# A change to a kernel

A Trainium2 kernel in raw Bass. Each change is traced through the code before it is run; then its result is given, and at the end why.

## The inputs

From the reference program:

~~~python
D_MODEL = 2048
BATCH = 1
SEQ = 256
DEPTH = 1
DEC_BATCH = 8
DEC_SEQ = 16
PAST_LEN = 256
CHUNK = 64
D_POOL = D_MODEL // 4
POOL_WINDOWS = (2, 4, 8, 16)
N_POOL_GROUPS = len(POOL_WINDOWS)
POOL_GROUP = D_POOL // N_POOL_GROUPS
POOL_HIST = max(POOL_WINDOWS) - 1
D_ATTN = D_MODEL - D_POOL
HEAD_DIM = 64
V_DIM = 2 * HEAD_DIM
N_HEADS = D_ATTN // V_DIM
ROT_DIM = HEAD_DIM // 4
ROPE_THETA = 500000.0
Q_BLOCK = 128
D_IN = D_POOL + 3 * D_ATTN
PEER_HEADS = 8
N_KEYS = 128
N_EXPERTS = N_KEYS * N_KEYS
D_KEY = 256
D_HALF = D_KEY // 2
PEER_TOPK = 16
PEER_BLOCK = 128
EPS = 1e-6
kernel_name = "hybrid_pool_diffattn_peer_stream_step"
_drawn_inputs = setup_inputs
def setup_inputs(seed: int = 0) -> dict:
    key = jax.random.key(seed)
    ks = jax.random.split(key, 24)
    f32 = jnp.float32
    nrm = lambda k, shp: jax.random.normal(k, shp, f32)
    return {
        "x_prompt": nrm(ks[0], (BATCH, SEQ, D_MODEL)),
        "x_sample": nrm(ks[1], (DEC_BATCH, DEC_SEQ, D_MODEL)),
        "cache_k": nrm(ks[2], (DEPTH, DEC_BATCH, PAST_LEN, N_HEADS, 2, HEAD_DIM)),
        "cache_v": nrm(ks[3], (DEPTH, DEC_BATCH, PAST_LEN, N_HEADS, V_DIM)),
        "state_pool": nrm(ks[4], (DEPTH, DEC_BATCH, POOL_HIST, D_POOL)),
        "norm1_g": 1.0 + 0.02 * nrm(ks[5], (DEPTH, D_MODEL)),
        "w_in": nrm(ks[6], (DEPTH, D_MODEL, D_IN)) * D_MODEL ** -0.5,
        "w_pool": nrm(ks[7], (DEPTH, N_POOL_GROUPS, POOL_GROUP, POOL_GROUP)) * POOL_GROUP ** -0.5,
        "pool_scale": 1.0 + 0.02 * nrm(ks[8], (DEPTH, D_POOL)),
        "q_norm_g": 1.0 + 0.02 * nrm(ks[9], (DEPTH, HEAD_DIM)),
        "k_norm_g": 1.0 + 0.02 * nrm(ks[10], (DEPTH, HEAD_DIM)),
        "lambda_q1": 0.1 * nrm(ks[11], (DEPTH, HEAD_DIM)),
        "lambda_k1": 0.1 * nrm(ks[12], (DEPTH, HEAD_DIM)),
        "lambda_q2": 0.1 * nrm(ks[13], (DEPTH, HEAD_DIM)),
        "lambda_k2": 0.1 * nrm(ks[14], (DEPTH, HEAD_DIM)),
        "subln_g": 1.0 + 0.02 * nrm(ks[15], (DEPTH, V_DIM)),
        "w_out": nrm(ks[16], (DEPTH, D_MODEL, D_MODEL)) * D_MODEL ** -0.5,
        "norm2_g": 1.0 + 0.02 * nrm(ks[17], (DEPTH, D_MODEL)),
        "w_pq": nrm(ks[18], (DEPTH, D_MODEL, PEER_HEADS * D_KEY)) * D_MODEL ** -0.5,
        "sub_keys": nrm(ks[19], (DEPTH, 2, N_KEYS, D_HALF)) * D_HALF ** -0.5,
        "u_tab": nrm(ks[20], (DEPTH, N_EXPERTS, D_MODEL)) * D_MODEL ** -0.5,
        "v_tab": nrm(ks[21], (DEPTH, N_EXPERTS, D_MODEL)) * PEER_HEADS ** -0.5,
    }
def setup_inputs(seed=0):
    import zlib
    import numpy as np
    out = dict(_drawn_inputs(seed))
    spreads = {}
    factors = {'pool_scale': 50.08, 'q_norm_g': 2.983, 'subln_g': 36.058, 'norm2_g': 19.117}
    for name, (base, spread) in spreads.items():
        noise = np.random.default_rng([zlib.crc32(name.encode()), seed]).standard_normal(out[name].shape)
        drawn = base * np.exp(spread * noise) if base else spread * noise
        out[name] = __import__('jax').numpy.asarray(drawn.astype(out[name].dtype))
    for name, factor in factors.items():
        out[name] = (out[name] * factor).astype(out[name].dtype)
    return out
~~~

## The kernel

This version passes the check below. Parts that the changes do not touch are left out, as marked.

~~~python
import math
from contextlib import ExitStack
import numpy as np
import concourse.bass as bass
from concourse import mybir
P = 128
D = 2048
KC = D // P
SEQ, DEC_B, DEC_S, PAST = 256, 8, 16, 256
NT = (SEQ + DEC_B * DEC_S) // P
T = NT * P
DPOOL, DATT, HEADS, HD, VD = 512, 1536, 12, 64, 128
# ... lines 13 to 16 left out
PH, TOPK, NKEY = 8, 16, 128
# ... lines 18 to 21 left out
W = 512
# ... lines 23 to 42 left out
TU = SEQ
DOTS = PH * TOPK
LAST_DOT = 124
NUB = 5
UR = 4
# ... lines 48 to 51 left out
    i = m - SECOND
    return (1, i // 2) if i >= 0 and i % 2 == 0 and i < 2 * N_PARTS else None
def quarter_place(q):
    return q if q < SAMPLE_PLACE else q + 1
def tile_place(t):
    return SAMPLE_PLACE if t == NT - 1 else QUARTERS + 1
def dots_after(m):
    return min(DOTS, max(m + 1 - DOTS_FROM, 0) * DOTS // (LAST_DOT - DOTS_FROM))
TD = SEQ
N_SCATTER = TD // P * PH * TOPK
SLOTS = PH * TOPK
# ... lines 63 to 68 stand in the diff
C_ID, C_IOTA, C_ROPE, C_PM, C_SM, C_SEL, C_CV, C_INV = 0, 128, 256, 304, 368, 608, 736, 738
C_AD = C_INV + 64
C_END = C_AD + 6
def constants():
    c = np.zeros((P, C_END), np.float32)
    c[:, C_ID:C_ID + P] = np.eye(P, dtype=np.float32)
    c[:, C_IOTA:C_IOTA + P] = np.arange(P, dtype=np.float32)
    inv = np.float32(500000.0) ** (-np.arange(0, 16, 2, dtype=np.float32) / np.float32(16))
    pos = np.concatenate([np.arange(SEQ), PAST + np.arange(P) % DEC_S]).astype(np.float32)
    ang = (pos[:, None] * inv[None, :].astype(np.float32)).astype(np.float32)
    rope = np.stack([np.cos(ang), np.sin(ang)], 1).astype(np.float32)
    c[:, C_ROPE:C_PM] = rope.reshape(NT, P, 16).transpose(1, 0, 2).reshape(P, 48)
    c[0:64, C_PM:C_SM] = NEG
    c[:, C_SM:C_SEL] = NEG
    c[:, C_SM + 112:C_SM + 128] = 0.0
    for h in range(HG):
        for m in range(2):
            for q in range(DEC_S):
                c[32 * h + 16 * m + q, C_SEL + 32 * h + q] = 1.0
            c[32 * h + 16 * m:32 * h + 16 * m + 16, C_CV + m] = 1.0
    for g in range(4):
        w = 2 ** (g + 1)
# ... lines 91 to 97 stand in the diff
    ALU, ACT, AX = mybir.AluOpType, mybir.ActivationFunctionType, mybir.AxisListType
    ds = bass.ds
    ctx = ExitStack()
    with ctx:
        ctx.enter_context(nc.allow_non_contiguous_dma(reason="small vectors"))
        KB = 1024
        base = (nc.sbuf_base + 63) // 64 * 64
        arena = ctx.enter_context(nc.sbuf_tensor("arena", [P, 207 * 256], F32, align_bytes=64))
        def at(name, kb, shape, dt=F32):
            return nc.alloc_sbuf_tensor_at(name, shape, dt, offset=base + int(kb * KB))
        xTh = at("xT_hi", 0, [P, KC, T], F32R)
        xTl = at("xT_lo", 24, [P, KC, T], F32R)
        ringH = at("ring_hi", 48, [P, 2, D], F32R)
        ringL = at("ring_lo", 64, [P, 2, D], F32R)
        raw = at("raw", 80, [P, 2, D])
# ... lines 113 to 115 left out
        MX, WK = 101.5, 149.5
        mixTh = at("mixT_hi", MX, [P, KC, T], F32R)
        mixTl = at("mixT_lo", MX + 24, [P, KC, T], F32R)
# ... lines 119 to 140 left out
        lin = at("lambda_in", MX + 6, [P, 384])
        xin = at("x_tiles", WK, [P, NT, D])
        gbc = at("norm_gain", WK + 24, [P, D])
        junk = at("squares", WK + 32, [P, D])
# ... lines 145 to 152 left out
        pP = at("p_prompt", MX, [P, 2, 2, 256])
        Wp = at("w_prompt", MX + 4, [P, 256])
        WTp = at("wT_prompt", MX + 5, [P, 2, P])
        qkT = at("qkT_prompt", MX + 24, [P, 2, 512])
# ... lines 157 to 167 left out
        ptok = at("pool_tok", 0, [P, NT, W])
        hist = at("pool_hist", WK + 42, [P, W])
        wpl = at("w_pool", WK + 44, [P, 4, P])
        hh = at("h", WK, [P, NT, D])
        scores = at("scores", MX, [P, NT, D])
# ... lines 173 to 177 left out
        rootB = at("roots", WK + 56.5, [P, SEQ])
# ... lines 179 to 183 left out
        ti = at("top_index", WK + 51, [P, NT, 16, 16], U32)
        tf = at("top_index_f", WK + 54, [P, 16, 16])
        bv = at("best", WK + 55, [P, PH, 16])
        bi = at("best_index", WK + 40, [P, PH, 16], U32)
        bhl = at("best_hl", WK + 40.5, [P, 2, PH, 16], U32)
        bhf = at("best_hl_f", WK + 55.5, [P, 2, PH, 16])
        route = at("route", MX + 43, [P, NT, 3, PH * TOPK])
        routeU = at("route_place", MX + 43, [P, NT, 3, PH * TOPK], U32)
        bst = prm[:, 424:440].rearrange("p (a h) -> p a h", a=2)
        rawu = [at("u_raw0", MX + 24, [P, D])[:, :], at("u_raw1", MX + 32, [P, D])[:, :], raw[:, 0, :], raw[:, 1, :]]
# ... lines 194 to 200 stand in the diff
        zero = at("zeros", WK + 56.5, [P, TD])
        gt = at("g_tile", MX, [P, 2, 2, TD])
        at_ = at("a_tile", MX + 4, [P, 2, 2, TD])
        wt = at("w_tile", MX + 8, [P, 2, 2, TD])
        wth = at("w_hi", MX + 12, [P, 2, 2, TD], F32R)
        wtl = at("w_lo", MX + 16, [P, 2, 2, TD], F32R)
        vraw = [at("v_raw0", WK + 32, [P, D])[:, :], at("v_raw1", WK + 40, [P, D])[:, :],
# ... lines 208 to 221 stand in the diff
            return names[n]
        S_const, small_in = sem("s_const"), sem("small_in")
        x_in = [sem(f"x_in{i}") for i in range(NT)]
        g_in1, g_in2 = sem("gain1_in"), sem("gain2_in")
        raw_ready = [sem("raw_ready0"), sem("raw_ready1")]
        hi_done, lo_done, split_used = sem("hi_done"), sem("lo_done"), sem("split_used")
        n_sq, n_rt, n_ready, tr_ready, tr_hi, tr_free = (sem(x) for x in "n_sq n_rt n_ready tr_ready tr_hi tr_free".split())
        gain_turn, gain_ev = sem("gain_turned"), sem("gain_ready")
        dg_ready, root_bc, root_ev, u_scaled = (sem(x) for x in "dg_ready root_bc root_ev u_scaled".split())
        lam_a, lam_b, lam_c = sem("lam_sums"), sem("lam_exp"), sem("lam_ready")
# ... lines 232 to 235 left out
        p_tr, p_qkT, p_S, p_mx, p_exp, p_W, p_WT, p_WTe, p_o, p_oe = (sem("p_" + x) for x in "tr qkT S mx exp W WT WTe o oe".split())
# ... lines 237 to 243 left out
        key_in, key_tr, key_ev, qT_rdy, qT_ev, sc_rdy, sc_ev = (sem(x) for x in "key_in key_tr key_ev qT_rdy qT_ev sc_rdy sc_ev".split())
        best_rdy, best_exp, rt_ready = (sem(x) for x in "best_rdy best_exp rt_ready".split())
        g_zero, g_scat = sem("g_zeroed"), sem("g_scattered")
        u_in = [sem(f"u_in{i}") for i in range(UR)]
        u_turn, u_hi_done, u_lo_done, u_used, gelu_done = (sem(x) for x in "u_turn u_hi u_lo u_used gelu_done".split())
        a_store = [sem("a_store0"), sem("a_store1")]
        ag_in = [sem("ag_in0"), sem("ag_in1")]
        v_in = [sem(f"v_in{i}") for i in range(VS)]
        row_in = [sem(f"row_in{i}") for i in range(NVB)]
        row_used = sem("row_used")
        x_row, x_bank = sem("x_row_ready"), sem("x_bank_ready")
        urow_in = [sem(f"urow_in{i}") for i in range(NUB)]
        dot_done, dot_gelu = sem("dot_done"), sem("dot_gelu")
# ... lines 257 to 270 left out
        def _(sp):
            def load(n, slot, parts, free):
                sp.wait_ge(free[0], free[1])
                for dst, src in parts:
                    sp.dma_start(dst, src).then_inc(raw_ready[slot], 16)
            def weight_step(n, slot, w, kq, cols):
                load(n, slot, [(raw[:, slot, k * W:(k + 1) * W], w[(kq * KQ + k) * P:(kq * KQ + k + 1) * P, cols])
                               for k in range(KQ)], (lo_done, n + 1))
            with sp.Fori(0, NG) as g:
                for s in range(12):
                    if s == 1:
                        sp.wait_ge(x_in[NT - 1], 16)
                    blk, kq = divmod(s, 4)
                    weight_step(g * 12 + s, s % 2, I["w_in"][0], kq, ds(g * GW + DPOOL + blk * DATT, W))
            for kq in range(4):
                weight_step(BASE_POOL + kq, kq % 2, I["w_in"][0], kq, ds(0, W))
            for nb in range(4):
                for i, kq in enumerate(W_OUT_ORDER):
                    weight_step(nb * 4 + (BASE_WOUT + i), i % 2, I["w_out"][0], kq, slice(nb * W, (nb + 1) * W))
            with sp.Fori(0, 4) as nb:
                for kq in range(4):
                    weight_step(nb * 4 + (BASE_WPQ + kq), kq % 2, I["w_pq"][0], kq, ds(nb * W, W))
            def u_load(m, slot):
                sp.dma_start(rawu[slot], I["u_turned"][ds(m, 1), :, :].rearrange("o p d -> p (o d)")).then_inc(u_in[slot], 16)
            sp.wait_ge(split_used, BASE_WPQ + 2)
            u_load(0, 0)
            u_load(1, 1)
            for m in range(2):
                sp.wait_ge(lo_done, BASE_U + m + 1)
                u_load(2 + m, 2 + m)
            with sp.Fori(1, P // UR) as it:
                for q in range(UR):
                    sp.wait_ge(u_used, it * UR + (q + 1 - UR))
                    u_load(it * UR + q, q)
# ... lines 305 to 317 stand in the diff
            sp.wait_ge(u_used, P - 3)
            v_weights(2, 2)
# ... lines 320 to 327 stand in the diff
                    v_routes(it * 2 + par, par)
                    for q in range(2):
                        s = 2 * par + q
                        sp.wait_ge(lo_done, it * VS + (s + BASE_V - 1))
                        v_weights(it * VS + s, s)
            sp.wait_ge(row_used, SLOTS)
            sp.dma_start(y_rows[NT - 1], hh[:, NT - 1, :]).then_inc(y_out, 16)
            for t in range(NT - 1):
                for half in range(2):
                    sp.wait_ge(y_done, 4 * t + 2 * half + 2)
                    cols = slice(half * 2 * W, (half + 1) * 2 * W)
                    sp.dma_start(y_rows[t][:, cols], hh[:, t, cols]).then_inc(y_out, 16)
            sp.wait_ge(y_out, 16 * (1 + 2 * (NT - 1)))
            sp.wait_ge(kv_stored, NG * 96)
            sp.wait_ge(pool_out, 16 * 9)
        @block.gpsimd
        def _(pool):
# ... lines 345 to 347 left out
            for m, nme in enumerate(("q_norm_g", "k_norm_g")):
# ... lines 349 to 351 left out
            for m, nme in enumerate(("lambda_q1", "lambda_k1", "lambda_q2", "lambda_k2")):
# ... lines 353 to 358 left out
            with pool.Fori(0, NG) as g:
                def k_load(b):
                    loop_wait(s_kt, g * 8 + (b + 1))
                    kv = I["cache_k"][0, b].rearrange("(c p) h m e -> p c (h m e)", p=P)
                    pool.dma_start(kc[:, b % 2, :, :], kv[:, :, ds(g * GW, GW)]).then_inc(kc_in[b % 2], 16)
                k_load(0)
                for b in range(DEC_B):
# ... lines 366 to 370 left out
                    pool.dma_start(vc[:, j, :, :], vv[:, :, ds(g * GW, GW)]).then_inc(vc_in[j], 16)
                    if b == 1:
# ... lines 373 to 376 left out
                        ks = O["k_sample"][0].rearrange("b s h m e -> (b s) (h m e)")
                        vv = O["v_sample"][0].rearrange("b s h e -> (b s) (h e)")
                        for t in range(2):
                            pool.dma_start(kp[t * P:(t + 1) * P, ds(g * GW, GW)], qk[:, 1, t, :]).then_inc(kv_stored, 16)
                            pool.dma_start(vp[t * P:(t + 1) * P, ds(g * GW, GW)], vs[:, t, :]).then_inc(kv_stored, 16)
                        pool.dma_start(ks[:, ds(g * GW, GW)], qk[:, 1, 2, :]).then_inc(kv_stored, 16)
                        pool.dma_start(vv[:, ds(g * GW, GW)], vs[:, 2, :]).then_inc(kv_stored, 16)
            pool.wait_ge(proj_free, 3 + 30)
            pool.dma_start(O["pool_prompt"][0, 0], ptok[P - HIST:P, 1, :]).then_inc(pool_out, 16)
            for b in range(DEC_B):
# ... lines 387 to 396 stand in the diff
                pool.indirect_dma_start(
                    out=urow[i % NUB][:, :], out_offset=None, in_=I["u_tab"][0],
                    in_offset=bass.IndirectOffsetOnAxis(ap=routeU[:, NT - 1, 1, i:i + 1], axis=0)).then_inc(urow_in[i % NUB], 16)
            def scatter(t, j):
                pool.indirect_dma_start(
                    out=places, out_offset=bass.IndirectOffsetOnAxis(ap=routeU[:, t, 2, j:j + 1], axis=0),
                    in_=route[:, t, 0, j:j + 1], in_offset=None, compute_op=ALU.add).then_inc(g_scat, 16)
            gathered = 0
            for j in range(SLOTS):
                if j % (2 * TOPK) == 0:
# ... lines 407 to 419 left out
            for j in range(SLOTS):
                if gathered < DOTS and j % 3 < 2:
                    gather_dot(gathered)
                    gathered += 1
                if j % TOPK == 0:
                    pool.wait_ge(g_scat, 16 * (SLOTS + j))
                scatter(1, j)
            while gathered < DOTS:
                gather_dot(gathered)
                gathered += 1
            rows = I["v_tab"][0]
            def gather_row(k):
                if k >= NVB:
                    pool.wait_ge(row_used, k - NVB + 1)
# ... lines 434 to 443 stand in the diff
            A = nc.scalar.activation
            for one in (p_oe, s_kTe, s_exp, s_we, s_oe):
                act.sem_inc(one, 1)
            xp = [I["x_prompt"][0, 0:P, :], I["x_prompt"][0, P:2 * P, :], I["x_sample"].rearrange("b s d -> (b s) d")]
            act.dma_start(cst[:, :], I["cst"]).then_inc(S_const, 16)
            act.dma_start(grow[0:KC, :], I["norm1_g"].rearrange("o (k c) -> (o k) c", c=P)).then_inc(g_in1, 16)
            act.dma_start(grow[KC:2 * KC, :], I["norm2_g"].rearrange("o (k c) -> (o k) c", c=P)).then_inc(g_in1, 16)
            def split_hi(n, slot, src=None):
                if src is None:
                    act.wait_ge(raw_ready[slot], n * 32 + (64 - 32 * (slot % 2)))
                act.wait_ge(split_used, n + 1)
                A(ringH[:, slot, :], raw[:, slot, :], ACT.Copy).then_inc(hi_done, 1)
            def x_hi(p, k):
                act.wait_ge(tr_ready, p * KC + k + 1)
                A(xTh[:, k, :], bank[4 + k % 4][:, 0:T], ACT.Copy, scale=gT[:, p * KC + k:p * KC + k + 1]).then_inc(tr_hi, 1)
# ... lines 459 to 461 left out
            def roots():
                A(rtx, ssx, ACT.Sqrt, scale=1.0 / D, bias=epsv).then_inc(n_rt, 1)
# ... lines 464 to 466 left out
            A(gT, bank[3][:, 0:2 * KC], ACT.Copy).then_inc(gain_ev, 1)
# ... lines 468 to 480 left out
            with act.Fori(0, NG) as g:
                def evac_block(blk, tiles=range(NT)):
                    dst = qk[:, blk, :, :] if blk < 2 else vs[:, :, :]
                    for t in tiles:
                        wait_block(act, t, g * 3 + blk, g * 12 + (4 * blk + 3))
                        act.wait_ge(n_ready, 1)
                        A(dst[:, t, :], bank[t][:, :], ACT.Copy, scale=rrx[:, t:t + 1]).then_inc(proj_free, 1)
# ... lines 488 to 497 left out
                def p_evac(h):
                    act.wait_ge(p_tr, g * 4 + (h + 1))
                    A(qkT[:, h % 2, :], bank[0][:, :], ACT.Copy).then_inc(p_qkT, 1)
# ... lines 501 to 508 left out
                def p_wev(m):
                    nkt = m % 2 + 1
                    act.wait_ge(p_WT, g * 8 + (m + 2))
                    A(WTp[:, 0:nkt, :].rearrange("p a b -> p (a b)"), bank[3][:, 0:nkt * P], ACT.Copy).then_inc(p_WTe, 1)
                def p_oev(m):
                    act.wait_ge(p_o, g * 8 + (m + 1))
                    A(oall[:, m, :], bank[3][:, 0:P], ACT.Copy).then_inc(p_oe, 1)
                def s_kev(b):
                    act.wait_ge(s_kt, g * 8 + (b + 3))
                    for i in range(2):
                        last = A(kTc[:, b % 2, 2 * i:2 * i + 2, :].rearrange("p h k -> p (h k)"), bank[4 + i][:, :], ACT.Copy)
# ... lines 520 to 524 left out
                A(qTs[:, :, :].rearrange("p h t -> p (h t)"), bank[6][:, :], ACT.Copy).then_inc(sTe, 1)
                A(kTn[:, :, :].rearrange("p h t -> p (h t)"), bank[7][:, :], ACT.Copy).then_inc(sTe, 1)
# ... lines 527 to 530 left out
                for b in range(DEC_B):
# ... lines 532 to 541 left out
                    A(wTs[:, :, :].rearrange("p a b -> p (a b)"), bank[7][:, 0:384], ACT.Copy).then_inc(s_we, 1)
# ... lines 543 to 551 left out
                    A(oall[:, 8 + b, :], bank[7][:, 0:P], ACT.Copy).then_inc(s_oe, 1)
                act.wait_ge(s_oe, g * 8 + 9)
                act.wait_ge(p_oe, g * 8 + 9)
                A(sq[:, 0:D], oall[:, :, :].rearrange("p a b -> p (a b)"), ACT.Square).then_inc(o_sq, 1)
# ... lines 556 to 558 left out
                for i in range(4):
                    act.wait_ge(o_t, g * 4 + (i + 1))
                    if i < 2:
                        A(mixTh[:, ds(g * 4 + (4 + 2 * i), 2), 0:SEQ], bank[3 + i][:, :].rearrange("p (h t) -> p h t", h=2),
                          ACT.Copy, scale=subg).then_inc(o_hi, 1)
                    else:
                        for b in range(4):
                            c0 = SEQ + 16 * (4 * (i - 2) + b)
                            last = A(mixTh[:, ds(g * 4 + 4, 4), c0:c0 + 16],
                                     bank[3 + i][:, b * P:(b + 1) * P].rearrange("p (h t) -> p h t", h=4)[:, :, 0:16],
                                     ACT.Copy, scale=subg)
# ... lines 570 to 576 left out
            for t in range(NT):
                wait_block(act, t, 9, BASE_POOL + 3)
                A(ptok[:, t, :], bank[t][:, :], ACT.Copy, scale=rrx[:, t:t + 1]).then_inc(proj_free, 1)
            for t in range(NT):
                act.dma_start(hh[:, t, :], xp[t]).then_inc(h_in, 16)
            act.dma_start(gbc[:, :], I["norm2_g"].broadcast_to([P, D])).then_inc(g_in2, 16)
            split_hi(BASE_WOUT + 1, 1)
            act.wait_ge(pl_zero, 1)
            for gg in range(4):
                act.wait_ge(pl_tr, gg + 1)
                A(ub[:, gg, 16:272], bank[3 + gg][:, 0:256], ACT.Copy)
                A(ub[:, gg, 272:528].rearrange("p (b s) -> p b s", b=8)[:, :, 16:32],
                  bank[3 + gg][:, 256:384].rearrange("p (b s) -> p b s", b=8), ACT.Copy).then_inc(pl_up, 1)
            act.wait_ge(pl_tr, 5)
            for gg in range(4):
                last = A(ub[:, gg, 272:528].rearrange("p (b s) -> p b s", b=8)[:, :, 1:16],
                         bank[7][:, gg * 120:(gg + 1) * 120].rearrange("p (b s) -> p b s", b=8), ACT.Copy)
# ... lines 594 to 596 left out
            for gg in range(4):
                act.wait_ge(pl_mm, gg + 1)
                A(mixTh[:, gg, :], bank[3 + gg][:, 0:T], ACT.Copy, scale=pscale[:, gg:gg + 1]).then_inc(pl_hi, 1)
# ... lines 600 to 605 left out
            def score_evac(nb):
                for t in range(NT):
                    act.wait_ge(sc_rdy, nb * 3 + t + 1)
                    act.wait_ge(n_ready, 2)
                    A(scores[:, t, nb * W:(nb + 1) * W], bank[4 + t][:, :], ACT.Copy, scale=rrx[:, t:t + 1]).then_inc(sc_ev, 1)
            def q_evac(nb):
                for sub in range(4):
# ... lines 613 to 616 left out
                    A(qTk[:, sub, :], bank[sub][:, 0:T], ACT.Copy).then_inc(qT_ev, 1)
            def u_hi(m):
                act.wait_ge(u_in[m % UR], 16 * (m // UR) + 16)
                if m >= UR:
                    act.wait_ge(u_used, m - UR + 1)
                else:
                    act.wait_ge(split_used, BASE_U + 1 + m // 2)
                A(uH[m % UR], rawu[m % UR].rearrange("p (b e) -> p b e", e=P), ACT.Copy).then_inc(u_hi_done, 1)
            for s in range(16):
# ... lines 626 to 634 left out
                if s == 3:
                    act.wait_ge(key_tr, 1)
                    A(keyT[:, :, :].rearrange("p c k -> p (c k)"), bank[7][:, 0:256], ACT.Copy).then_inc(key_ev, 1)
                if s == 4:
                    act.wait_ge(root_bc, 1)
                    act.wait_ge(g_zero, 16 * (P // 8))
                    A(rootB[:, :], bank[7][:, 256:512], ACT.Copy).then_inc(root_ev, 1)
                if s % 4 == 0 and s:
                    q_evac(s // 4 - 1)
                if s % 4 == 1 and s > 1:
                    score_evac(s // 4 - 1)
                for quarter, part in QUARTER_IN_PQ.get(s - 1, ()):
                    if part == 2:
                        act.wait_ge(best_rdy, quarter + 1)
                        A(bv[:, 2 * quarter:2 * quarter + 2, :], bv[:, 2 * quarter:2 * quarter + 2, :], ACT.Exp).then_inc(best_exp, 1)
            for m in range(2):
                u_hi(m)
# ... lines 652 to 664 stand in the diff
                for quarter, part in QUARTER_IN_U.get(m - 1, ()):
                    if part == 2:
# ... lines 667 to 677 stand in the diff
            def w_hi(j, par):
                act.wait_ge(w_mult, j + 1)
# ... lines 680 to 694 stand in the diff
            with act.Fori(1, P // VS) as it:
                for s in range(VS):
                    act.wait_ge(split_used, it * VS + (s + BASE_V - 1))
                    v_hi(it * VS + s, s, it)
                    if s % 2 == 0:
                        act.wait_ge(split_used, it * VS + (s + BASE_V))
                        w_hi(it * 2 + s // 2, s // 2)
        @block.vector
        def _(dve):
            V = nc.vector
            def drain():
                dve.drain()
            def refined_rsqrt(r, root, total, tmp, n):
                V.reciprocal(r, root)
                V.tensor_scalar(total, total, 1.0 / n, EPS, ALU.mult, ALU.add)
# ... lines 710 to 714 left out
                V.tensor_scalar(tmp, tmp, -0.5, 1.5, ALU.mult, ALU.add)
# ... lines 716 to 720 left out
            dve.sem_inc(u_scaled, UR)
# ... lines 722 to 729 left out
            def row_roots(p):
                dve.wait_ge(n_rt, p + 1)
                refined_rsqrt(rrx, rtx, ssx, nwt[:, 0:NT], D)
# ... lines 733 to 746 left out
            V.tensor_reduce(lamin[:, 0:2], lin[:, 256:384].rearrange("p (m e) -> p m e", m=2), AX.X, ALU.add).then_inc(lam_a, 1)
# ... lines 748 to 750 left out
            V.tensor_scalar(lamv, lamv, LAM_INIT, None, ALU.add)
# ... lines 752 to 756 left out
            with dve.Fori(0, NG) as g:
                rope = cst[:, C_ROPE:C_PM].rearrange("p (t c e) -> p t c e", t=NT, c=2)
                tmp = sq[:, 0:4 * 192].rearrange("p (k t h e) -> p k t h e", k=4, t=NT, h=8)
                for s in range(SPLIT, 12):
# ... lines 761 to 763 left out
                    if s in (5, 9):
                        dve.wait_ge(q_sq, g * 2 + (m + 1))
                        V.tensor_reduce(ss48[:, c24], sq[:, m * 3 * GW:(m + 1) * 3 * GW].rearrange("p (a e) -> p a e", e=HD),
                                        AX.X, ALU.add).then_inc(q_ss, 1)
# ... lines 768 to 775 left out
                    elif s in (7, 11):
# ... lines 777 to 780 left out
                        for k, (a, b) in enumerate(((x1, cos), (x2, sin), (x2, cos), (x1, sin))):
# ... lines 782 to 784 left out
                        V.tensor_tensor(qh[:, :, :, 8:16], tmp[:, 2], tmp[:, 3], ALU.add).then_inc(qk_ready, 1)
                pm = cst[:, C_PM:C_SM]
                def p_max(m):
# ... lines 788 to 791 left out
                    V.tensor_tensor(s2[:, :, nk - 64:nk], s2[:, :, nk - 64:nk], pm.unsqueeze(1).broadcast_to([P, 2, 64]), ALU.add)
# ... lines 793 to 813 left out
                def s_max(b):
                    dve.wait_ge(s_S, g * 8 + (b + 2))
                    V.tensor_tensor(bank[6][:, 256:384], bank[6][:, 256:384], cst[:, C_SM + 112 - 16 * b:C_SM + 240 - 16 * b], ALU.add)
# ... lines 817 to 843 left out
                V.tensor_reduce(so16, sq[:, 0:D].rearrange("p (a e) -> p a e", e=VD), AX.X, ALU.add).then_inc(o_ss, 1)
# ... lines 845 to 850 left out
                for i in range(4):
                    dve.wait_ge(o_hi, g * 4 + (i + 1))
                    if i < 2:
                        mh = mixTh[:, ds(g * 4 + (4 + 2 * i), 2), 0:SEQ]
                        ml = mixTl[:, ds(g * 4 + (4 + 2 * i), 2), 0:SEQ]
                        V.scalar_tensor_tensor(out=ml, in0=bank[3 + i][:, :].rearrange("p (h t) -> p h t", h=2), scalar=subg,
                                               in1=mh.bitcast(F32), op0=ALU.mult, op1=ALU.subtract).then_inc(o_lo, 1)
                    else:
                        for b in range(4):
                            c0 = SEQ + 16 * (4 * (i - 2) + b)
                            last = V.scalar_tensor_tensor(
                                out=mixTl[:, ds(g * 4 + 4, 4), c0:c0 + 16],
                                in0=bank[3 + i][:, b * P:(b + 1) * P].rearrange("p (h t) -> p h t", h=4)[:, :, 0:16], scalar=subg,
                                in1=mixTh[:, ds(g * 4 + 4, 4), c0:c0 + 16].bitcast(F32), op0=ALU.mult, op1=ALU.subtract)
# ... lines 865 to 873 left out
            for g in range(4):
                lo_c = 2 * w - 1
                V.tensor_tensor(dsts[g][:, g:4, lo_c:UP], src[:, g:4, lo_c:UP], src[:, g:4, lo_c - w:UP - w], ALU.add)
# ... lines 877 to 897 left out
            def add_residual(nb, tiles=range(NT)):
                for t in tiles:
                    wait_block(dve, t, 10 + nb, BASE_WOUT + 4 * nb + 3)
                    hs = hh[:, t, nb * W:(nb + 1) * W]
                    V.tensor_tensor(hs, bank[t][:, :], hs, ALU.add).then_inc(h_done, 1)
# ... lines 903 to 910 left out
            def sweep(n):
                nb, step = divmod(n, N_SWEEPS)
                dve.wait_ge(sc_ev, 3 * nb + 3)
# ... lines 914 to 927 left out
            def route_index(t, c, part):
# ... lines 929 to 933 left out
                else:
                    V.tensor_reduce(route[:, t:t + 1, 1 + c, :].rearrange("p o (h k) -> p (o h) k", h=PH), eqb[:, :, :, :], AX.X, ALU.add)
            def routing_part(t, j):
                if j == 0:
                    V.tensor_copy(tf[:, :, :], ti[:, t, :, :])
                    V.tensor_tensor(cand[:, :, :].rearrange("p h (a b) -> p h a b", a=TOPK), tvh[:, t, :, 0, :].unsqueeze(3).broadcast_to(full),
                                    tvh[:, t, :, 1:2, :].broadcast_to(full), ALU.add)
# ... lines 941 to 951 left out
                elif j == 6:
                    V.tensor_copy(bst[:, 0, :], bv[:, :, 0])
                    V.tensor_scalar(bhl[:, 0], bi[:, :, :], 4, None, ALU.logical_shift_right)
                    V.tensor_scalar(bhl[:, 1], bi[:, :, :], 15, None, ALU.bitwise_and)
                    drain()
                    V.tensor_tensor(bv[:, :, :], bv[:, :, :], bst[:, 0, :].unsqueeze(2).broadcast_to([P, PH, TOPK]), ALU.subtract).then_inc(best_rdy, 1)
                    V.tensor_copy(bhf[:, :, :, :], bhl[:, :, :, :])
                elif j < 12:
                    route_index(t, (j - 7) // 3, (j - 7) % 3)
                else:
                    route_index(t, 1, 2)
                    dve.wait_ge(best_exp, tile_place(t) + 1)
                    V.tensor_reduce(bst[:, 0, :], bv[:, :, :], AX.X, ALU.add)
                    drain()
                    V.reciprocal(bst[:, 1, :], bst[:, 0, :])
                    drain()
                    V.tensor_tensor(route[:, t:t + 1, 0, :].rearrange("p o (h k) -> p (o h) k", h=PH), bv[:, :, :],
                                    bst[:, 1, :].unsqueeze(2).broadcast_to([P, PH, TOPK]), ALU.mult)
# ... lines 970 to 976 stand in the diff
                    V.tensor_scalar(routeU[:, t:t + 1, 2, :].rearrange("p o x -> p (o x)"), place, cst[:, C_AD + NT + t:C_AD + NT + t + 1],
                                    cst[:, C_AD + t:C_AD + t + 1], ALU.mult, ALU.add).then_inc(rt_ready, 1)
                drain()
            few = [P, 2, TOPK, TOPK]
            def routing_quarter(nb, j):
                heads, places, pair = slice(2 * nb, 2 * nb + 2), slice(32 * nb, 32 * nb + 32), (2 * nb, 2 * nb + 1)
                k = slice(0, 8) if j == 0 else slice(8, 16)
                if j == 0:
                    V.tensor_copy(tf[:, 4 * nb:4 * nb + 4, :], ti[:, 0, 4 * nb:4 * nb + 4, :])
                    V.tensor_tensor(cand4[:, :, :].rearrange("p h (a b) -> p h a b", a=TOPK),
                                    tvh[:, 0, heads, 0, :].unsqueeze(3).broadcast_to(few),
                                    tvh[:, 0, heads, 1:2, :].broadcast_to(few), ALU.add)
                    drain()
                elif j == 1:
                    for i, h in enumerate(pair):
                        V.match_replace(cand4[:, i, :], bv[:, h, 0:8], cand4[:, i, :], NEG)
                    drain()
                if j < 2:
                    for i, h in enumerate(pair):
                        V.max(bv[:, h, k], cand4[:, i, :])
                    drain()
                    for i, h in enumerate(pair):
                        V.max_index(bi[:, h, k], bv[:, h, k], cand4[:, i, :])
                elif j == 2:
                    V.tensor_copy(bst[:, 0, heads], bv[:, heads, 0])
                    V.tensor_scalar(bhl[:, 0, heads], bi[:, heads, :], 4, None, ALU.logical_shift_right)
                    V.tensor_scalar(bhl[:, 1, heads], bi[:, heads, :], 15, None, ALU.bitwise_and)
                    drain()
                    V.tensor_tensor(bv[:, heads, :], bv[:, heads, :], bst[:, 0, heads].unsqueeze(2).broadcast_to([P, 2, TOPK]),
                                    ALU.subtract).then_inc(best_rdy, 1)
                    V.tensor_copy(bhf[:, :, heads, :], bhl[:, :, heads, :])
                elif j < 5:
                    c = j - 3
                    V.tensor_tensor(eq4[:, :, :, :], bhf[:, c, heads].unsqueeze(3).broadcast_to(few),
                                    cst[:, C_IOTA:C_IOTA + 16].unsqueeze(1).unsqueeze(1).broadcast_to(few), ALU.is_equal)
                    drain()
                    V.tensor_tensor(eq4[:, :, :, :], eq4[:, :, :, :], tfh[:, heads, c:c + 1, :].broadcast_to(few), ALU.mult)
                    drain()
                    V.tensor_reduce(route[:, 0:1, 1 + c, places].rearrange("p o (h k) -> p (o h) k", h=2), eq4[:, :, :, :], AX.X, ALU.add)
                else:
                    dve.wait_ge(best_exp, quarter_place(nb) + 1)
                    V.tensor_reduce(bst[:, 0, heads], bv[:, heads, :], AX.X, ALU.add)
                    drain()
                    V.reciprocal(bst[:, 1, heads], bst[:, 0, heads])
                    drain()
                    V.tensor_tensor(route[:, 0:1, 0, places].rearrange("p o (h k) -> p (o h) k", h=2), bv[:, heads, :],
                                    bst[:, 1, heads].unsqueeze(2).broadcast_to([P, 2, TOPK]), ALU.mult)
# ... lines 1024 to 1030 stand in the diff
                drain()
            def u_lo(m):
                dve.wait_ge(u_hi_done, m + 1)
                V.tensor_tensor(uL[m % UR].rearrange("p (b e) -> p b e", e=P), rawu[m % UR].rearrange("p (b e) -> p b e", e=P),
                                uH[m % UR].bitcast(F32), ALU.subtract).then_inc(u_lo_done, 1)
            for s in range(16):
                split_lo(BASE_WPQ + s, s % 2)
                if s == 0:
                    add_residual(3)
                    V.memset(ones[:, :], 1.0)
                if s == 1:
# ... lines 1042 to 1046 left out
                    last.then_inc(dg_ready, 1)
                if s == 2:
                    dve.wait_ge(g_in2, 16)
                    V.scalar_tensor_tensor(out=xrow[:, :], in0=hh[:, NT - 1, :], scalar=rrx[:, NT - 1:NT], in1=gbc[:, :],
                                           op0=ALU.mult, op1=ALU.mult).then_inc(x_row, 1)
                    drain()
                for i, n in enumerate(SWEEPS_AT.get(s, ())):
                    sweep(n)
                    if s == 15:
                        u_lo(i)
                for quarter, part in QUARTER_IN_PQ.get(s, ()):
# ... lines 1058 to 1071 stand in the diff
            sweep(3 * N_SWEEPS - 1)
            dots = 0
            for m in range(P):
                if m >= 2:
                    u_lo(m)
                if m < N_SWEEPS:
                    sweep(3 * N_SWEEPS + m)
                for quarter, part in QUARTER_IN_U.get(m, ()):
                    routing_quarter(quarter, part)
                if tile_part(m):
                    routing_part(*tile_part(m))
# ... lines 1083 to 1085 left out
                if m >= UR - 1:
                    scaled(m - (UR - 1))
            def w_product(j):
                dve.wait_ge(ag_in[j % 2], 32 * (j // 2 + 1))
                V.tensor_tensor(wt[:, j % 2, :, :], at_[:, j % 2, :, :], gt[:, j % 2, :, :], ALU.mult).then_inc(w_mult, 1)
# ... lines 1091 to 1093 left out
            def add_row(k):
# ... lines 1095 to 1098 left out
                dve.wait_ge(row_in[k % NVB], 16 * (k // NVB + 1))
# ... lines 1100 to 1102 left out
                V.scalar_tensor_tensor(out=acc, in0=vrow[k % NVB][:, :], scalar=wval[:, k:k + 1], in1=acc,
                                       op0=ALU.mult, op1=ALU.add).then_inc(row_used, 1)
# ... lines 1105 to 1114 left out
            for m in range(P):
# ... lines 1116 to 1122 left out
                while added < min(SLOTS, SLOTS * (m + 1 - LAG) // (P - LAG - 2)):
                    add_row(added)
                    added += 1
            for t in range(NT - 1):
                for c in range(4):
                    dve.wait_ge(acc_done, 4 * t + c + 1)
                    ysl = hh[:, t, c * W:(c + 1) * W]
                    V.tensor_tensor(ysl, bank[4 * t + c][:, :], ysl, ALU.add).then_inc(y_done, 1)
        @block.tensor
        def _(pe):
# ... lines 1133 to 1151 left out
            def weight_tile(n, slot, kq, t, xh, xl, free, order=(0, 1, 2, 3), turned=None):
# ... lines 1153 to 1157 left out
                for k in range(KQ):
                    c = slice(k * W, (k + 1) * W)
# ... lines 1160 to 1327 left out
            def key_scores(nb):
                pe.wait_ge(qT_ev, nb * 4 + 4)
                pe.wait_ge(key_ev, 1)
                if nb:
                    pe.wait_ge(sc_ev, nb * 3)
# ... lines 1333 to 1337 left out
            for nb in range(4):
                for kq in range(4):
# ... lines 1340 to 1344 left out
                    for sub in subs:
# ... lines 1346 to 1349 left out
                        for k in range(KQ):
                            c = slice(k * W + sub * P, k * W + (sub + 1) * P)
# ... lines 1352 to 1375 left out
            def u_step(m, q):
                pe.wait_ge(u_scaled, m + 1)
                pe.wait_ge(u_lo_done, m + 1)
                for b in range(KC):
                    c = slice(b * P, (b + 1) * P)
                    last = three(bank[q][:, 0:TU], uH[q][:, b, :], uL[q][:, c], xTh[:, b, 0:TU], xTl[:, b, 0:TU], b == 0, b == KC - 1)
                last.then_inc(u_used, 1)
            with pe.Fori(0, P // UR) as it:
                for q in range(UR):
                    u_step(it * UR + q, q)
            def v_step(m, par, q, s, begin=False, end=False):
                pe.wait_ge(lo_done, m + (BASE_V + 3))
                for t in range(TD // P):
                    for c in range(4):
                        cs = slice(c * W, (c + 1) * W)
                        ts = slice(t * P, (t + 1) * P)
                        last = three(bank[4 * t + c][:, :], wth[:, par, q, ts], wtl[:, par, q, ts],
# ... lines 1393 to 1397 left out
            pe.wait_ge(u_scaled, P + UR)
# ... lines 1399 to 1412 left out
OUTS = [("y_prompt", (1, SEQ, D)), ("y_sample", (DEC_B, DEC_S, D)), ("k_prompt", (1, 1, SEQ, HEADS, 2, HD)),
# ... lines 1414 to 1416 left out
def kernel(**inputs):
# ... lines 1418 to 1426 left out
    arrays["in_u_turned"] = _np.ascontiguousarray(rows.transpose(1, 3, 2, 0)).reshape(P, P, D)
    for name, a in arrays.items():
        ins[name[3:]] = nc.dram_tensor(name, a.shape, _mybir.dt.from_np(a.dtype), kind="ExternalInput").ap()
    for name, shape in OUTS:
        outs[name] = nc.dram_tensor("out_" + name, shape, _mybir.dt.float32, kind="ExternalOutput").ap()
# ... lines 1432 to 1434 left out
~~~

## The check

Each version is built for the chip and then run in the instruction-level simulator with its race detector on. The run must end, and the outputs must be finite and agree with the reference within bounds. A version can fail by a data race, a semaphore race, a deadlock, NaN or inf, wrong values, a read of memory that it has not written, or a refusal by the build. The simulator fills memory that was never written with NaN and refuses most reads of bytes that still belong to an earlier tile. The race detector takes semaphore waits and drains, with what follows from them, as order. Queue order serves between TensorE's matmuls and transposes, except in the row-tile case below; on another engine it does not order a compute instruction's write after an earlier compute instruction's read, whatever the distance. It also counts as data races, when nothing orders them, two engines on one PSUM bank and 32-partition quadrant, reads included; two matmuls from different row tiles of one tiling mode into one bank and quadrant; and two Pool instructions in which different Q7 cores both read or both write the same 16 partitions, the cores being counted from each operand's start partition. A wait on an engine's compute instruction covers its earlier compute instructions. Most reads of SBUF or PSUM bytes last written under another tensor's name are refused, padding included.

## Change 1, to the kernel above

~~~diff
--- before.py
+++ after.py
@@ -63,6 +63,7 @@
 NVB = 5
 VS = 4
 LAG = 4
+HALF = P // 2
 AHEAD = 3
 SPLIT = AHEAD + 1
 W_OUT_ORDER = (1, 2, 3, 0)
@@ -91,7 +92,7 @@
         c[:, C_INV + 16 * g:C_INV + 16 * g + 16] = 1.0 / np.minimum(np.arange(16) + 1, w)
     tok = np.arange(NT)[None, :] * P + np.arange(P)[:, None]
     c[:, C_AD:C_AD + NT] = tok
-    c[:, C_AD + NT:C_AD + 2 * NT] = [TD, TD, TU]
+    c[:, C_AD + NT:C_AD + 2 * NT] = 2 * TD
     return c
 def hybrid_layer(nc, I, O):
     F32, F32R, U32 = mybir.dt.float32, mybir.dt.float32r, mybir.dt.uint32
@@ -194,7 +195,7 @@
         uH = [ringH[:, 0, :].rearrange("p (b e) -> p b e", e=P), ringL[:, 0, :].rearrange("p (b e) -> p b e", e=P),
               xTh[:, :, TU:T], xTl[:, :, TU:T]]
         uL = [at(f"u_lo{i}", kb, [P, D], F32R)[:, :] for i, kb in enumerate((MX + 24, MX + 32, 80, 88))]
-        aout = at("gelu_out", MX + 40, [P, 2, TU])
+        aout = at("gelu_out", WK + 24, [P, 2, 2, TU])
         urow = [at(f"u_row{i}", kb, [P, D]) for i, kb in enumerate((MX, MX + 8, MX + 16, 56, 72))]
         xrow = at("x_rows", WK + 24, [P, D])
         adot = at("a_dots", MX + 47.5, [P, DOTS])
@@ -208,14 +209,14 @@
                 at("v_raw2", MX + 24, [P, D])[:, :], at("v_raw3", MX + 32, [P, D])[:, :]]
         vH = [ringH[:, 0, :], ringH[:, 1, :], at("v_hi2", 0, [P, D], F32R)[:, :], at("v_hi3", 8, [P, D], F32R)[:, :]]
         vL = [ringL[:, 0, :], ringL[:, 1, :], at("v_lo2", 16, [P, D], F32R)[:, :], at("v_lo3", 24, [P, D], F32R)[:, :]]
-        vrow = [at(f"v_row{i}", kb, [P, D]) for i, kb in enumerate((WK + 24, 32, 40, 80, 88))]
+        vrow = [at(f"v_row{i}", kb, [P, D]) for i, kb in enumerate((32, 40, 80, 88, WK + 24))]
         wval = at("w_values", WK + 48.5, [P, SLOTS])
         psum = ctx.enter_context(nc.psum_tensor("banks", [P, 8, 512], F32))
         bank = [psum[:, i, :] for i in range(8)]
         xbank = psum[:, 4:8, :]
         pS = [psum[:, 1:3, 0:P], psum[:, 1:3, P:3 * P]]
-        Gd = nc.dram_tensor("g_dense", (P, P, TD), F32, kind="Internal").ap()
-        Ad = nc.dram_tensor("a_dense", (P, P, TU), F32, kind="Internal").ap()
+        Gd = nc.dram_tensor("g_dense", (HALF, P, 2, TD), F32, kind="Internal").ap()
+        Ad = nc.dram_tensor("a_dense", (HALF, P, 2, TU), F32, kind="Internal").ap()
         names = {}
         def sem(n):
             names[n] = ctx.enter_context(nc.semaphore(n))
@@ -305,13 +306,13 @@
             def v_weights(m, slot):
                 sp.dma_start(vraw[slot], v_v[:, ds(m, 1), :].rearrange("p o d -> p (o d)")).then_inc(v_in[slot], 16)
             def v_routes(j, par):
-                sp.dma_start(gt[:, par, :, :], Gd[ds(j * 2, 2), :, :].rearrange("q p t -> p q t")).then_inc(ag_in[par], 16)
-                sp.dma_start(at_[:, par, :, :], Ad[ds(j * 2, 2), :, 0:TD].rearrange("q p t -> p q t")).then_inc(ag_in[par], 16)
+                sp.dma_start(gt[:, par, :, :], Gd[ds(j, 1), :, :, :].rearrange("o p q t -> (o p) q t")).then_inc(ag_in[par], 16)
+                sp.dma_start(at_[:, par, :, :], Ad[ds(j, 1), :, :, :].rearrange("o p q t -> (o p) q t")).then_inc(ag_in[par], 16)
             sp.wait_ge(rt_ready, ROUTED)
             v_weights(0, 0)
             v_weights(1, 1)
             for k in range(2):
-                sp.wait_ge(a_store[k], 16 * 2)
+                sp.wait_ge(a_store[k], 16)
             sp.wait_ge(dot_done, DOTS)
             sp.wait_ge(g_scat, 16 * N_SCATTER)
             v_routes(0, 0)
@@ -320,8 +321,8 @@
             sp.wait_ge(u_used, P - 2)
             v_weights(3, 3)
             v_routes(1, 1)
-            sp.wait_ge(a_store[0], 16 * 64)
-            sp.wait_ge(a_store[1], 16 * 64)
+            sp.wait_ge(a_store[0], 16 * (HALF // 2))
+            sp.wait_ge(a_store[1], 16 * (HALF // 2))
             with sp.Fori(1, P // VS) as it:
                 for par in range(2):
                     sp.wait_ge(w_mult, it * 2 + (par - 1))
@@ -387,10 +388,10 @@
                 pool.dma_start(O["pool_sample"][0, b], ptok[16 * b + 1:16 * b + 16, 2, :]).then_inc(pool_out, 16)
             pool.wait_ge(z_done, 2)
             for b in range(P // 8):
-                pool.dma_start(Gd[8 * b:8 * b + 8, :, :].rearrange("m p t -> p m t"),
+                pool.dma_start(Gd.rearrange("m p q t -> (m p q t)").rearrange("(b p r t) -> b p r t", p=P, r=8, t=TD)[b],
                                zero[:, 0:TD].unsqueeze(1).broadcast_to([P, 8, TD])).then_inc(g_zero, 16)
             pool.wait_ge(g_zero, 16 * (P // 8))
-            places = Gd.rearrange("m p (t o) -> (m p t) o", o=1)
+            places = Gd.rearrange("m p q (t o) -> (m p q t) o", o=1)
             def gather_dot(i):
                 if i >= NUB:
                     pool.wait_ge(dot_done, i - NUB + 1)
@@ -434,10 +435,11 @@
                 pool.indirect_dma_start(
                     out=vrow[k % NVB][:, :], out_offset=None, in_=rows,
                     in_offset=bass.IndirectOffsetOnAxis(ap=routeU[:, NT - 1, 1, k:k + 1], axis=0)).then_inc(row_in[k % NVB], 16)
-            pool.wait_ge(dot_done, DOTS)
-            gather_row(0)
             pool.wait_ge(u_used, P)
-            for k in range(1, SLOTS):
+            for k in range(SLOTS):
+                if k == NVB - 1:
+                    for b in range(2):
+                        pool.wait_ge(a_store[b], 16 * (HALF // 2))
                 gather_row(k)
         @block.scalar
         def _(act):
@@ -652,13 +654,18 @@
             def best_weights(n, heads):
                 act.wait_ge(best_rdy, n + 1)
                 A(bv[:, heads, :], bv[:, heads, :], ACT.Exp).then_inc(best_exp, 1)
-            def gelu(m, k):
-                act.wait_ge(u_scaled, m + (UR + 1))
-                A(aout[:, k, :], aout[:, k, :], ACT.Gelu_apprx_tanh).then_inc(gelu_done, 1)
-                act.wait_ge(gelu_done, m + 1)
-                act.dma_start(Ad[m], aout[:, k, :]).then_inc(a_store[k], 16)
+            def gelu(j):
+                act.wait_ge(u_scaled, 2 * j + (UR + 2))
+                pair = aout[:, j % 2, :, :].rearrange("p q x -> p (q x)")
+                A(pair, pair, ACT.Gelu_apprx_tanh).then_inc(gelu_done, 1)
+                act.wait_ge(gelu_done, j + 1)
+                act.dma_start(Ad[j].rearrange("p q x -> p (q x)"), pair).then_inc(a_store[j % 2], 16)
             q_evac(3)
             score_evac(3)
+            act.wait_ge(x_row, 1)
+            act.wait_ge(sc_ev, 4 * NT)
+            act.wait_ge(root_ev, 1)
+            A(xbank, xrow[:, :].rearrange("p (b x) -> p b x", x=W), ACT.Copy).then_inc(x_bank, 1)
             for m in range(1, P):
                 if m >= 2:
                     u_hi(m)
@@ -667,11 +674,8 @@
                         best_weights(quarter_place(quarter), slice(2 * quarter, 2 * quarter + 2))
                 if tile_part(m - 1) and tile_part(m - 1)[1] == 6:
                     best_weights(tile_place(tile_part(m - 1)[0]), slice(0, PH))
-                if m >= UR:
-                    gelu(m - UR, m % 2)
-                if m == UR:
-                    act.wait_ge(x_row, 1)
-                    A(xbank, xrow[:, :].rearrange("p (b x) -> p b x", x=W), ACT.Copy).then_inc(x_bank, 1)
+                if m > UR and m % 2:
+                    gelu((m - UR) // 2)
             def v_hi(m, s, sets):
                 act.wait_ge(v_in[s], sets * 16 + 16)
                 A(vH[s], vraw[s], ACT.Copy).then_inc(hi_done, 1)
@@ -680,15 +684,13 @@
                 A(wth[:, par, :, :], wt[:, par, :, :], ACT.Copy).then_inc(wh_done, 1)
             act.wait_ge(u_used, P - 3)
             v_hi(0, 0, 0)
-            gelu(P - 4, 0)
             act.wait_ge(dot_done, DOTS)
             A(adot[:, :], adot[:, :], ACT.Gelu_apprx_tanh).then_inc(dot_gelu, 1)
-            gelu(P - 3, 1)
-            gelu(P - 2, 0)
+            gelu(HALF - 2)
             act.wait_ge(u_used, P - 1)
             v_hi(1, 1, 0)
             w_hi(0, 0)
-            gelu(P - 1, 1)
+            gelu(HALF - 1)
             v_hi(2, 2, 0)
             w_hi(1, 1)
             v_hi(3, 3, 0)
@@ -970,7 +972,13 @@
                     i1 = route[:, t:t + 1, 1, :].rearrange("p o x -> p (o x)")
                     i2 = route[:, t:t + 1, 2, :].rearrange("p o x -> p (o x)")
                     place = bhf[:, 0, :, :].rearrange("p h k -> p (h k)")
-                    V.scalar_tensor_tensor(out=place, in0=i2, scalar=float(P), in1=i1, op0=ALU.mult, op1=ALU.add)
+                    odd = bhl[:, 0, :, :].rearrange("p h k -> p (h k)")
+                    V.tensor_copy(odd, i2)
+                    V.scalar_tensor_tensor(out=place, in0=i2, scalar=float(HALF), in1=i1, op0=ALU.mult, op1=ALU.add)
+                    drain()
+                    V.tensor_scalar(odd, odd, 1, None, ALU.bitwise_and)
+                    drain()
+                    V.scalar_tensor_tensor(out=place, in0=odd, scalar=0.5 - HALF, in1=place, op0=ALU.mult, op1=ALU.add)
                     V.scalar_tensor_tensor(out=routeU[:, t:t + 1, 1, :].rearrange("p o x -> p (o x)"), in0=i1, scalar=float(P), in1=i2,
                                            op0=ALU.mult, op1=ALU.add)
                     drain()
@@ -1024,7 +1032,13 @@
                     i1 = route[:, 0:1, 1, places].rearrange("p o x -> p (o x)")
                     i2 = route[:, 0:1, 2, places].rearrange("p o x -> p (o x)")
                     place = bhf[:, 0, heads, :].rearrange("p h k -> p (h k)")
-                    V.scalar_tensor_tensor(out=place, in0=i2, scalar=float(P), in1=i1, op0=ALU.mult, op1=ALU.add)
+                    odd = bhl[:, 0, heads, :].rearrange("p h k -> p (h k)")
+                    V.tensor_copy(odd, i2)
+                    V.scalar_tensor_tensor(out=place, in0=i2, scalar=float(HALF), in1=i1, op0=ALU.mult, op1=ALU.add)
+                    drain()
+                    V.tensor_scalar(odd, odd, 1, None, ALU.bitwise_and)
+                    drain()
+                    V.scalar_tensor_tensor(out=place, in0=odd, scalar=0.5 - HALF, in1=place, op0=ALU.mult, op1=ALU.add)
                     drain()
                     V.tensor_scalar(routeU[:, 0:1, 2, places].rearrange("p o x -> p (o x)"), place, cst[:, C_AD + NT:C_AD + NT + 1],
                                     cst[:, C_AD:C_AD + 1], ALU.mult, ALU.add).then_inc(rt_ready, 1)
@@ -1058,14 +1072,13 @@
                     routing_quarter(quarter, part)
             def scaled(m):
                 dve.wait_ge(u_used, m + 1)
-                if m >= 2:
-                    dve.wait_ge(a_store[m % 2], 16 * (m // 2))
+                if m >= 4 and m % 2 == 0:
+                    dve.wait_ge(a_store[m // 2 % 2], 16 * (m // 4))
                 if m == 0:
                     dve.wait_ge(root_ev, 1)
-                V.tensor_tensor(aout[:, m % 2, :], bank[m % UR][:, 0:TU], rootB[:, :], ALU.mult).then_inc(u_scaled, 1)
+                    dve.wait_ge(x_bank, 1)
+                V.tensor_tensor(aout[:, m // 2 % 2, m % 2, :], bank[m % UR][:, 0:TU], rootB[:, :], ALU.mult).then_inc(u_scaled, 1)
             def dot(i):
-                if i == 0:
-                    dve.wait_ge(x_bank, 1)
                 dve.wait_ge(urow_in[i % NUB], 16 * (i // NUB + 1))
                 row = urow[i % NUB]
                 V.tensor_tensor_reduce(row[:, :], row[:, :], xbank.rearrange("p b x -> p (b x)"), 1.0, 0.0, ALU.mult, ALU.add, adot[:, i:i + 1]).then_inc(dot_done, 1)
~~~

### Trace

1. The hunks, in order.
- `HALF = 64`.
- The multiplier columns at `C_AD + NT` become 512.
- `aout` moves to WK+24 as [P,2,2,256], 4 KiB.
- `vrow` is reordered to 32, 40, 80, 88, WK+24.
- `Gd` and `Ad` become (64,128,2,256).
- SP's `v_routes` and its `a_store` waits change (16, then 16*32).
- Pool's zeroing view and `places` view change. Its `dot_done` wait before the row gathers goes, and an `a_store` wait appears at k = 4.
- ScalarE: `gelu(j)` works on pairs, and the `xbank` copy moves ahead of the m loop.
- VectorE: the place arithmetic uses `odd` in `bhl`. `scaled` has new waits and indices, and `dot` loses its `x_bank` wait.

2. Place arithmetic. Is the address right? The target is element [i2//2][i1][i2%2][t], flat ((i2//2)*128 + i1)*512 + (i2%2)*256 + t. The code forms i2*64 + i1 + odd*(0.5-64).
- i2=6, i1=5: 389 = 3*128+5.
- i2=7: 448+5-63.5 = 389.5, and times 512 this adds exactly 256.
- i2=127, i1=127: 8128+127-63.5 = 8191.5, times 512 = 4194048, plus t up to 255 gives 4194303, the last element.
All of these lie below 2^24 and halves are exact in fp32. The token column `tok` is below 256 for tiles 0 and 1. Tile 2's slot-2 places feed no printed scatter: `scatter(1, j)` is tile 1, and the gathers use row 1 of tile 2.

3. `odd` is a U32 view of `bhl[:, 0]`, written by `V.tensor_copy(odd, i2)` before any read. Its earlier reader, the copy into `bhf`, sits in part 6 (or quarter part 2), which ends in `drain()`. After the copy and the first `place` write a `drain()` follows, then the bitwise AND on an integer tensor (the form already applied to `bi`), then `drain()`, then the second `place`. The Trainium skill says the VectorE datapath converts integer streams to fp32, so a 0/1 integer `in0` beside a float `in1` is exact. In raw-bit mode the 1 is applied to a U32 stream, as 15 was.

4. Does an alias clobber i1 or i2? `routeU` row 1 overwrites i1 after the first `place` sum, and two drains stand between. The second `place` reads neither. The drain after the row-1 write precedes the row-2 write over i2. In the quarter form, the drain before `tensor_scalar` also stands. `vraw1` at WK+40 covers `bhl`, but SP loads it only after `rt_ready >= ROUTED`, and each increment comes after the `bhl` accesses.

5. Zeroing. The flat size is 64*128*2*256 = 4194304. One b covers 128*8*256 = 262144, so 16 slices, equal to P//8, cover everything. Source and target are both [128,8,256]. The `g_zero` counts stay at 16 DMAs.

6. gelu schedule. Odd m from 5 gives j=0, m=7 gives 1, m=127 gives 61; then `HALF - 2` = 62 and 63 follow, so 64 pairs in all. `u_scaled` starts at 4, and scaled(2j+1) brings it to 2j+6, which is the wait. j=0 needs 6, from scaled(1) at VectorE's m=4. That trip needs u_hi(4), done in ScalarE's m=4, one trip earlier. j=61 needs 128, from scaled(123) at m=126, after u_hi(126). No cycle.

7. Reuse of `aout`. scaled(4) writes half 0 of buffer 0 after a_store[0]>=16 (pair 0). scaled(6) waits a_store[1]>=16, and scaled(8) waits a_store[0]>=32, pairs 0 and 2. scaled(124) waits 496, that is 31 stores, pairs 0 to 60. scaled(126) waits 496 on a_store[1], pairs 1 to 61. Odd m follow under the preceding even wait. gelu(60) runs at ScalarE's m=125 and gelu(61) at m=127, so both are reachable. Stores on one semaphore never overlap, because the later pair's first scaled waits for the earlier store. Counts therefore cannot be met by mixed increments.

8. Does the new `aout` hit `xrow` (WK+24..32)? Only its first 4 KiB. Writes start with scaled(0), which waits `x_bank`, raised by the copy that reads `xrow`. Lines placing `cand`, `eqb` and the like are left out. Still, the kernel before the change passed, so such scratch could not have lain over live `xrow` unordered. A scratch used only later is not excluded by this, but tile 1 uses the same names.

9. `xbank` copied earlier: banks 4 to 7. Banks 4 to 6 hold scores; `sc_ev >= 12` covers all evacuations, which themselves waited on the matmuls. Bank 7: the key copy and the root copy precede `root_ev`, and that is waited. TensorE's u_steps use banks 0 to 3. `x_row` comes from s=2, so the wait ends. scaled(0), at VectorE m=3, waits for a copy that depends on u_hi(0), u_hi(1) and the last scores only. TensorE reaches those scores before any u_step.

10. Could a dot run before scaled(0)? Lines 1083-1085 and DOTS_FROM are left out. `urow` 0 to 2 sit over `scores` at MX..MX+24, read by sweeps until m = N_SWEEPS-1, and the sample routes must exist first. An early dot looks unlikely, though not closed by a printed line.

11. Row gathers. The waits removed with `dot_done`: `vrow[0..3]` occupy 32..48 and 80..96, while `urow` occupies MX..MX+24, 56..64, 72..80; disjoint. The low pair overlays `xTl` and the high pair overlays `raw`/`uL[2..3]`, whose last readers come before u_used = P. `vrow[4]` overlays `aout`; k=4 first waits 512 on both stores, which is 32 pairs each. The next use of that slot is k=9, later.

12. Does that wait deadlock? gelu(63) follows w_hi(0), which needs w_product(0), which needs SP's `v_routes(0, 0)`: a_store>=16 each, dots, and scatters, the dots' gathers and the scatters all queued on Pool before k=0. `add_row(4)` needs m+1-4 >= 5 trips, m around 8, by which time scaled(127) must have run for TensorE to pass `u_scaled, P + UR`. The first rows need only k=0..3. The tail order of VectorE is left out, but ScalarE's demands on it are only weaker than before: gelu(62) needs scaled(125) where 126 was needed.

13. v_routes. `Ad[0]` and `Ad[1]` are covered by 16 on each semaphore; loop trips from j=2 follow the waits for 512. `Gd[ds(j, 1)]` becomes [128,2,256], matching `gt[:, par]`, with q selecting i2 = 2j+q, as v weight m. `Ad[j]` flattened is [128,512], equal to the pair. j ends at 31*2+1 = 63.

14. Weighing. No fault was met. The riskiest new access is the write of `aout` over `xrow`, closed by `dve.wait_ge(x_bank, 1)` in scaled(0); next is vrow[4] over `aout`, closed by Pool's waits for 512. What remains is the unseen dot start and scratch placement. The forecast is that the version passes.

Verdict before the run: it passes the check (chance of passing: 85 in 100).

### Result

The version passed the check. It also gave the right result on a Trainium2 chip.

## Why change 1 passed

A near version failed with a data race:

~~~text
RaceCondition: Single-core race (core 0)
WRITE(v_row0_136) without proper synchronization with prior op READ(gelu_out_114) that updates a_store0 to 480, but this WRITE only waited on a_store0 >= 464. Both are SDMA packets (numbered per (queue, engine) ring, over the whole run, in the order their producers registered them): prior is packets on HWDGE queue of Activation (qActDynamicHW) engines 0,1,2,3,4,5,6,7,8,9,10,11,12,13,14,15 (#68 on engine 0); current is packets on SWDGE queue 0 (qPoolDynamic) engines 0,1,2,3,4,5,6,7,8,9,10,11,12,13,14,15 (#486 on engine 0): different DMA queues, and nothing but a waited semaphore orders packets  [cut]
[cut]
~~~

From that version to this one:

~~~diff
--- before.py
+++ after.py
@@ -210,5 +210,5 @@
         vH = [ringH[:, 0, :], ringH[:, 1, :], at("v_hi2", 0, [P, D], F32R)[:, :], at("v_hi3", 8, [P, D], F32R)[:, :]]
         vL = [ringL[:, 0, :], ringL[:, 1, :], at("v_lo2", 16, [P, D], F32R)[:, :], at("v_lo3", 24, [P, D], F32R)[:, :]]
-        vrow = [at(f"v_row{i}", kb, [P, D]) for i, kb in enumerate((WK + 24, 32, 40, 80, 88))]
+        vrow = [at(f"v_row{i}", kb, [P, D]) for i, kb in enumerate((32, 40, 80, 88, WK + 24))]
         wval = at("w_values", WK + 48.5, [P, SLOTS])
         psum = ctx.enter_context(nc.psum_tensor("banks", [P, 8, 512], F32))
@@ -436,8 +436,9 @@
                     out=vrow[k % NVB][:, :], out_offset=None, in_=rows,
                     in_offset=bass.IndirectOffsetOnAxis(ap=routeU[:, NT - 1, 1, k:k + 1], axis=0)).then_inc(row_in[k % NVB], 16)
-            pool.wait_ge(dot_done, DOTS)
-            gather_row(0)
             pool.wait_ge(u_used, P)
-            for k in range(1, SLOTS):
+            for k in range(SLOTS):
+                if k == NVB - 1:
+                    for b in range(2):
+                        pool.wait_ge(a_store[b], 16 * (HALF // 2))
                 gather_row(k)
         @block.scalar
~~~

The riskiest point is that `aout`, now 4 KiB at `WK + 24`, shares bytes with one `vrow` buffer while ScalarE's DMAs still read it. In the near version that buffer was `vrow[0]`, and `gather_row(0)` ran after only `pool.wait_ge(dot_done, DOTS)`.

The message shows exactly this. The gather's write had `a_store0 >= 464` behind it, 29 stores, which matches the wait in `scaled(116)` inherited through the dots. The read that raises it to 480 is the 30th store, pair 58. The message does not name the gather. `gather_row(0)` is likely, because `gather_row(5)` follows `u_used` = P, which implies `scaled(123)` and so the 480 wait of `scaled(120)`.

In this version `vrow[4]` holds `WK + 24`. At `k == NVB - 1` Pool waits for `16 * (HALF // 2)` = 512 on both semaphores, all 32 stores of each, before the first write there. Slots 0 to 3 do not touch `aout`, so rows start without that wait.

The kernel before the change kept `aout` at `MX + 40`, apart from `vrow`. The deciding rule is the DMA skill page's and the message's: different queues are ordered only by a waited completion semaphore.

The trace in hindsight. The forecast was right. Step 11 decided it: `vrow[4]` overlays `aout`, and k=4 first waits for 512 on both semaphores. Step 12 showed that this wait cannot starve the first rows. The recounts hold: 4194303 as last place, `u_scaled` 128 for pair 61, 496 for `scaled(124)`, m = 8 for `add_row(4)`. Steps 8 and 10 rested on left-out scratch placements and on the unprinted start of the dots, and steps 9 and 12 partly on left-out TensorE and VectorE lines; the pass settles those doubts for the simulator, and the chip run gave the right result.

To carry over. When a buffer read by outgoing DMAs is moved under a buffer filled by another queue's gathers, count the store semaphore that each first overlapping gather has waited for, directly or through other engines, and compare it with the total number of stores.
